# A change to a kernel

A Trainium2 kernel in Tile. Each change is traced through the code before it is run; then its result is given, and at the end why.

## The inputs

From the reference program:

~~~python
D_MODEL = 1024
BATCH = 1
SEQ = 1024
DEPTH = 1
CHUNK = 64
DN_HEADS = 4
DN_DK = 128
DN_DV = 128
DN_CONV = 4
SG_GROUPS = 4
SG_GROUP_DIM = 128
SG_BLOCK = 128
FFN_DIM = 2816
FFN_CONV = 3
LN_EPS = 1e-5
RMS_EPS = 1e-6
L2_EPS = 1e-6
DEEPNORM_ALPHA = (2 * DEPTH) ** 0.25
DEEPNORM_BETA = (8 * DEPTH) ** -0.25
QK_W = DN_HEADS * DN_DK
V_W = DN_HEADS * DN_DV
SG_W = SG_GROUPS * SG_GROUP_DIM
IN_SPLIT_SIZES = (2 * QK_W + V_W, V_W, DN_HEADS, DN_HEADS, 2 * SG_W, 2 * D_MODEL)
IN_COLS = sum(IN_SPLIT_SIZES)
kernel_name = "hybrid_deltanet_spatialgate_convffn_deepnorm"
_first_inputs = setup_inputs
_narrow_inputs = setup_inputs
~~~

The reference program's inputs, by name, type and shape:

~~~text
x: float32 [1, 1024, 1024]
w_in: float32 [1, 1024, 5128]
conv_qkv: float32 [1, 4, 1536]
a_log: float32 [1, 4]
dt_bias: float32 [1, 4]
dn_norm_w: float32 [1, 128]
w_branch_a: float32 [1, 512, 1024]
sg_ln_g: float32 [1, 512]
sg_ln_b: float32 [1, 512]
w_spatial: float32 [1, 4, 128, 128]
b_spatial: float32 [1, 4, 128]
w_branch_b: float32 [1, 512, 1024]
w_out: float32 [1, 1024, 1024]
ln1_g: float32 [1, 1024]
ln1_b: float32 [1, 1024]
w_up: float32 [1, 1024, 5632]
conv_ffn: float32 [1, 3, 5632]
w_down: float32 [1, 2816, 1024]
ln2_g: float32 [1, 1024]
ln2_b: float32 [1, 1024]
~~~

## The kernel

This version passes the check below. Parts that the changes do not touch are left out, as marked.

~~~python
from contextlib import ExitStack
import concourse.bass as bass
import concourse.tile as tile
from concourse import mybir
from concourse.masks import make_identity
from concourse._compat import with_exitstack
F32 = mybir.dt.float32
F32R = mybir.dt.float32r
I32 = mybir.dt.int32
U8 = mybir.dt.uint8
AF = mybir.ActivationFunctionType
ALU = mybir.AluOpType
AX = mybir.AxisListType
P = 128
S = 1024
D = 1024
KT = D // P
NT = S // P
H = 4
FF = 2816
NF = FF // P
BS = 16
LEVELS = (16, 32, 64)
ALPHA = 2.0 ** 0.25
T512, T128, TTR = 0.216, 0.218, 0.109
LAT = {"t0": 11.22, "dt": 7.2, "gm": 3.62, "qkv": 4.02, "mv": 10.2, "mvh": 2.33, "mv2": 1.06, "solve": 15.4, "x": 1.04, "xt": 2.34, "r": 0.38,
       "u": 1.24, "s": 0.46, "fin": 7.14}
Q0, K0, V0, Z0, BETA0, U0, SV0, GA0, GB0 = 0, 512, 1024, 1536, 2048, 2056, 2568, 3080, 4104
@with_exitstack
def trunk(ctx: ExitStack, tc: tile.TileContext, x, w_in, conv_qkv, a_log, dt_bias, dn_norm_w, w_branch_a,
          sg_ln_g, sg_ln_b, w_spatial, b_spatial, w_branch_b, w_out, ln1_g, ln1_b, w_up, conv_ffn, w_down,
          ln2_g, ln2_b, out):
    nc = tc.nc
    sb = ctx.enter_context(tc.tile_pool(name="sb", bufs=1))
    ps = ctx.enter_context(tc.tile_pool(name="ps", bufs=1, space=bass.MemoryType.PSUM))
    count = [0]
    BUFS = {"xh": 4, "wr": 2, "wh": 2, "wl": 2, "y8": 10, "ob": 8}
    def name(tag):
        count[0] += 1
        return f"{tag}_{count[0]}"
    def tl(tag, shape, dt=F32, bufs=None):
        n = name(tag)
        return sb.tile([P] + list(shape), dt, tag=tag, name=n, bufs=bufs or BUFS.get(tag, 1))
    def pm():
        n = name("mm")
        return ps.tile([P, 1024], F32, tag="mm", name=n, bufs=2)
    def pq():
        n = name("sm")
        return ps.tile([P, 512], F32, tag="sm", name=n, bufs=4)
    SLOTS = ["gm", "zz", "dd", "dd", "kv", "kv", "xx", "xx"]
    def slot(tag, dt=F32):
        return tl(tag, [1040], dt, bufs=2 if tag in ("dd", "kv", "xx") else 1)
    def v3(ap, n):
        return ap.rearrange("p (a b) -> p a b", a=n)
    def bc(ap, n):
        return ap.unsqueeze(1).broadcast_to([P, n, ap.shape[-1]])
    def bl(ap, n):
        return ap.unsqueeze(2).broadcast_to([P, ap.shape[1], n])
    pool_lo = [True]
    def split(hi, lo, src, eng=nc.vector):
        nc.scalar.copy(hi, src)
        eng.tensor_tensor(out=lo, in0=src, in1=hi.bitcast(F32), op=ALU.subtract)
    TERMS = ((0, 0), (0, 1), (1, 0))
    xin = x[0].rearrange("(t p) d -> t p d", p=P)
    xr = []
    wsrc = w_in[0].rearrange("(k p) c -> p k c", p=P)
    wvr = []
    bdr = tl("bdr", [KT, 8])
    for t in range(NT):
        xt = tl("y8", [D])
        nc.sync.dma_start(xt, xin[t])
        xr.append(xt)
        if t == 1:
            nc.sync.dma_start(bdr, wsrc[:, :, BETA0:BETA0 + 8])
            for i in range(4):
                wv = tl("ob", [1024])
                for j in range(2):
                    nc.sync.dma_start(wv[:, 512 * j:512 * j + 512], wsrc[:, 2 * i + j, SV0:SV0 + 512])
                wvr.append(wv)
    ident = sb.tile([P, P], F32, tag="ident", name="ident")
    make_identity(nc, ident)
    triM = sb.tile([P, P], F32, tag="triM", name="triM")
    nc.gpsimd.memset(triM, 1.0)
    nc.gpsimd.affine_select(out=triM, in_=triM, pattern=[[1, P]], compare_op=ALU.is_ge, fill=0.0, base=0,
                            channel_multiplier=-1)
    triS = sb.tile([P, P], F32, tag="triS", name="triS")
    nc.gpsimd.memset(triS, 1.0)
    nc.gpsimd.affine_select(out=triS, in_=triS, pattern=[[1, P]], compare_op=ALU.is_ge, fill=0.0, base=-1,
                            channel_multiplier=-1)
    setup = tl("y8", [1024])
    lowS = setup[:, 896:1024]
    nc.gpsimd.memset(lowS, 1.0)
    nc.gpsimd.affine_select(out=lowS, in_=lowS, pattern=[[-1, P]], compare_op=ALU.is_ge, fill=0.0, base=-1,
                            channel_multiplier=1)
    lowR = sb.tile([P, P], F32R, tag="lowR", name="lowR")
    nc.vector.tensor_copy(lowR, lowS)
    lowF = lowR.bitcast(F32)
    nhalf = sb.tile([P, 16], F32, tag="nhalf", name="nhalf")
    nc.gpsimd.memset(nhalf, -0.5)
    pexp = sb.tile([P, 2, 4], F32, tag="pexp", name="pexp")
    nc.gpsimd.memset(pexp[:, 0], 0.5)
    nc.gpsimd.memset(pexp[:, 1], -0.5)
    cqr = setup[:, 512:640]
    nc.sync.dma_start(cqr[:48], conv_qkv[0].rearrange("k (t p) -> (k t) p", p=P))
    cfr = v3(setup[:, 640:896], 2)
    nc.sync.dma_start(cfr[:66], conv_ffn[0].rearrange("k (t p) -> (k t) p", p=P).rearrange("(a b) p -> b a p", a=2))
    wsr = v3(setup[:, 0:512], 4)
    nc.sync.dma_start(wsr, w_spatial[0].rearrange("g p q -> p g q"))
    bsb = tl("bsb", [4, P])
    nc.sync.dma_start(bsb, b_spatial[0].partition_broadcast(P))
    dnw = tl("dnw", [1])
    nc.sync.dma_start(dnw, dn_norm_w[0].rearrange("(p o) -> p o", o=1))
    alb = tl("alb", [2, H])
    nc.sync.dma_start(alb[:, 0], a_log[0].partition_broadcast(P))
    nc.sync.dma_start(alb[:, 1], dt_bias[0].partition_broadcast(P))
    sgp = tl("y8", [2, 512])
    nc.sync.dma_start(sgp[:, 0], sg_ln_g[0].partition_broadcast(P))
    nc.sync.dma_start(sgp[:, 1], sg_ln_b[0].partition_broadcast(P))
    xT = [[tl("xh", [KT, 512], F32R) for _ in range(2)] for _ in range(2)]
    def transpose_in(src, dst, t):
        half, off = divmod(t * P, 512)
        for g in range(2):
            pt = pq()
            for j in range(4):
                nc.tensor.transpose(pt[:, j * P:(j + 1) * P], src[:, (4 * g + j) * P:(4 * g + j + 1) * P], ident)
            split(dst[0][half][:, 4 * g:4 * g + 4, off:off + P], dst[1][half][:, 4 * g:4 * g + 4, off:off + P], v3(pt, 4))
    masks = {}
    blkR = sb.tile([P, P], F32R, tag="blkR", name="blkR")
    blkF = blkR.bitcast(F32)
    blkS = sb.tile([P, P], U8, tag="blkS", name="blkS")
    dmod = sb.tile([P, BS], F32, tag="dmod", name="dmod")
    def level_masks():
        setup2 = tl("wh", [1024])
        it_r, it_c, xor = (setup2[:, i * P:(i + 1) * P].bitcast(I32) for i in range(3))
        xorf, mtmp = setup2[:, 384:512], setup2[:, 512:640]
# ... lines 136 to 140 left out
        bint = setup2[:, 643:646].bitcast(I32)
        for n, k in enumerate(LEVELS):
            nc.vector.tensor_scalar(out=bint[:, n:n + 1], in0=it_r[:, 0:1], scalar1=k.bit_length() - 1, scalar2=1,
                                    op0=ALU.logical_shift_right, op1=ALU.bitwise_and)
# ... lines 145 to 148 left out
        nc.vector.tensor_tensor(out=blkS, in0=blkF, in1=triS, op=ALU.mult)
        nc.vector.tensor_reduce(out=dmod, in_=ident.rearrange("p (b i) -> p i b", i=BS), axis=AX.X, op=ALU.add)
        yield
        for n, k in enumerate(LEVELS):
            m = sb.tile([P, P], U8, tag=f"mk{k}", name=f"mk{k}")
            nc.vector.tensor_scalar(out=mtmp, in0=xorf, scalar1=float(k), scalar2=None, op0=ALU.is_ge)
            nc.vector.scalar_tensor_tensor(out=m, in0=xorf, scalar=float(2 * k), in1=mtmp, op0=ALU.is_lt, op1=ALU.mult)
            masks[k, "pair"] = m
            m = sb.tile([P, P], mybir.dt.bfloat16, tag=f"mt{k}", name=f"mt{k}")
            nc.vector.tensor_scalar(out=mtmp, in0=lowI, scalar1=bits[:, n:n + 1], scalar2=None, op0=ALU.mult)
            nc.vector.tensor_tensor(out=rest, in0=lowI, in1=mtmp, op=ALU.subtract)
            nc.vector.scalar_tensor_tensor(out=m, in0=triM, scalar=bits[:, n:n + 1], in1=rest, op0=ALU.mult, op1=ALU.add)
            masks[k, "tri"] = m
            yield
    wv_t = [[slot(SLOTS[i + 4 * j], F32R) for i in range(4)] for j in range(2)]
    def vproj(pp, t, ks, terms):
        half, off = divmod(t * P, 512)
        for k in ks:
            for a, b in terms:
                st = xT[a][half][:, k, off:off + P]
                mv = v3(wv_t[b][k // 2], 2)[:, k % 2]
                for i in range(2):
                    nc.tensor.matmul(pp[:, 512 * i:512 * i + 260], st, mv[:, 260 * i:260 * i + 260],
                                     start=(k, a, b) == (0, 0, 0), stop=(k, a, b) == (KT - 1, 1, 0))
    def rstd_of(var, n, eps, scale=1.0):
        r = tl("rstd", [16], bufs=4)
        nc.gpsimd.tensor_scalar(out=r[:, :n], in0=var, scalar1=scale, scalar2=eps, op0=ALU.mult, op1=ALU.add)
        nc.gpsimd.tensor_tensor(out=r[:, :n], in0=r[:, :n], in1=nhalf[:, :n], op=ALU.pow)
        return r
    vn = [tl("ob", [NT, P]) for _ in range(4)]
    bdl = tl("bdl", [NT, 8])
    with tc.manual_schedule(engines={mybir.EngineType.Activation, mybir.EngineType.DVE, mybir.EngineType.PE}):
# ... lines 181 to 209 left out
        def post_a(t, pab):
# ... lines 211 to 222 left out
            return t, vt, rs
        def post_b(t, vt, rs):
            for g in range(4):
                nc.vector.scalar_tensor_tensor(out=vn[g][:, t], in0=vt[:, g * P:(g + 1) * P], scalar=rs[:, 0:1],
                                               in1=sgp[:, 1, g * P:(g + 1) * P], op0=ALU.mult, op1=ALU.add)
# ... lines 228 to 244 left out
    gg, t0, t1, t2, t3 = (gtmp[:, 32 * i:32 * i + 32].rearrange("p (c h) -> p c h", c=NT) for i in range(5))
# ... lines 246 to 274 left out
    pt = pq()
# ... lines 276 to 278 left out
    pt = pq()
    for i in range(2):
        nc.tensor.transpose(pt[:, 66 * i:66 * i + 66], cfr[:66, i], ident[:66, :66])
    cf = tl("cf", [3, 2 * NF])
# ... lines 283 to 286 left out
    pt = pq()
# ... lines 288 to 290 left out
    nc.scalar.copy(wsT, v3(pt, 4))
    def load_w(*srcs):
        raw = tl("wr", [1024])
        hi = tl("wh", [1024], F32R)
        lo = tl("wl", [1024], F32R)
        a = srcs[0].shape[1]
        nc.sync.dma_start(v3(raw, a), srcs[0])
        if pool_lo[0]:
            nc.scalar.copy(hi, raw)
            nc.gpsimd.tensor_tensor(out=lo, in0=raw, in1=hi.bitcast(F32), op=ALU.subtract)
        else:
            split(hi, lo, raw)
        return v3(hi, a), v3(lo, a)
    def proj_half(pp, w, act, half, nk=KT, wcol=0):
        n = 0
        for a, b in TERMS:
            for k in range(nk):
                nc.tensor.matmul(pp[:, half * 512:(half + 1) * 512], w[a][:, k, wcol:wcol + P], act[b][half][:, k],
                                 start=n == 0, stop=n == 3 * nk - 1)
                n += 1
                yield T512
    def proj(c0):
        w = load_w(wsrc[:, :, c0:c0 + P])
        pp = pm()
        for half in range(2):
            yield from proj_half(pp, w, xT, half)
        return pp
    def run(gen):
        while True:
            try:
                next(gen)
            except StopIteration as e:
                return e.value
    def conv(pp, dst, taps):
        n = len(taps)
        nc.scalar.activation(dst, pp, AF.Copy, scale=taps[n - 1])
        for s in range(1, n):
            nc.vector.scalar_tensor_tensor(out=dst[:, s:], in0=pp[:, :S - s], scalar=taps[n - 1 - s], in1=dst[:, s:],
                                           op0=ALU.mult, op1=ALU.add)
    qkvt, zt = {}, {}
    def qkv(h):
        for ci in (4 + h, h, 8 + h):
            pp = yield from proj(ci * P)
            t = tl("y8", [S])
            conv(pp, t, [cq[:, j, ci:ci + 1] for j in range(4)])
            nc.scalar.activation(t, t, AF.Silu)
            qkvt[h, ci // 4] = t
    def ztile(h):
        pp = yield from proj(Z0 + h * P)
        t = tl("y8", [S])
        nc.scalar.activation(t, pp, AF.Silu)
        zt[h] = t
    ob = []
    def sgu(g):
        pp = yield from proj(U0 + g * P)
# ... lines 346 to 354 left out
        hi = tl("ob", [2, 512], F32R)
        lo = tl("ob", [2, 512], F32R)
        split(hi, lo, v3(u, 2))
        ob.append((hi, lo))
    def branch(o, w, wcol):
        pp = pm()
        for half in range(2):
            n = 0
            for a, b in TERMS:
                for k in range(4):
                    nc.tensor.matmul(pp[:, half * 512:(half + 1) * 512], w[a][:, k, wcol:wcol + P], o[k][b][:, half],
                                     start=n == 0, stop=n == 11)
                    n += 1
                    yield T512
        return pp
    def gate(c0):
        pp = yield from proj(c0)
        s = tl("y8", [S])
        nc.scalar.activation(s, pp, AF.Sigmoid)
        return s
    wb = w_branch_b[0].rearrange("(k p) c -> p k c", p=P)
    wa = w_branch_a[0].rearrange("(k p) c -> p k c", p=P)
    hraw = []
    wmix = [None]
    def mixed_b(d):
        s = yield from gate(GB0 + d * P)
        if d % 2 == 0:
            wmix[0] = load_w(wb[:, :, d * P:(d + 2) * P])
        pp = yield from branch(ob, wmix[0], (d % 2) * P)
        nc.vector.tensor_tensor(out=s, in0=s, in1=pp, op=ALU.mult)
        hraw.append(s)
# ... lines 386 to 388 left out
    def prep(h, hf):
        c0 = 4 * hf
        def ch(t, c):
            return t[:, (c0 + c) * P:(c0 + c + 1) * P]
# ... lines 393 to 395 left out
        for i, src in enumerate((ghi, glo)):
# ... lines 397 to 399 left out
        pd = pq()
# ... lines 401 to 403 left out
        AT, LT = v3(dd[:, 0:512], 4), v3(dd[:, 512:1024], 4)
# ... lines 405 to 408 left out
        pd = pq()
# ... lines 410 to 419 left out
        ss = tl("ss", [8], bufs=2)
        Z = v3(zz[:, 512 * hf:512 * hf + 512], 4)
# ... lines 422 to 452 left out
        LB = xx[:, 0:1024].rearrange("p (c t i) -> p c t i", c=4, t=BS)
# ... lines 454 to 494 left out
        x16, tmp = ld[:, 0], ld[:, 2]
# ... lines 496 to 543 left out
        st = None
# ... lines 545 to 586 left out
    def fin(h):
        for hf in range(2):
# ... lines 589 to 592 left out
            Z = v3(zz[:, 512 * hf:512 * hf + 512], 4)
# ... lines 594 to 609 left out
    for h in range(4):
        for g in (scan(h), fin(h), prep(h, 0), prep(h, 1)):
            streams.append([g, LAT["t0"]])
    def done(h):
        return (h, 0) in finned and (h, 1) in finned
    fillers = []
    for h in range(4):
        fillers.append((qkv(h), lambda h=h: h < 2 or done(h - 2)))
        fillers.append((ztile(h), lambda h=h: h == 0 or (h, 2) in qkvt))
# ... lines 619 to 623 left out
        fillers.append((mixed_b(d), lambda d=d: len(ob) == 4 and done(2) and (d < 2 or (3, 1) in prepped)))
    now, current = 0.0, None
    while streams or fillers or current:
        moved = False
        for s in streams:
# ... lines 629 to 636 left out
            cost, lat = step
            if lat is None:
                continue
            now += cost
            s[1] = now + lat
            moved = True
            break
        if moved:
            continue
        if current is None:
            for f in fillers:
                if f[1]():
                    current = f
                    fillers.remove(f)
                    break
        if current is not None:
            step = next(current[0], None)
            if step is None:
                current = None
            else:
                now += step
            continue
        now += 0.1
    oraw = zt
    pool_lo[0] = False
    oa = []
    for h in range(4):
        hi = slot(SLOTS[2 * h], F32R)
        lo = slot(SLOTS[2 * h + 1], F32R)
        hi, lo = hi[:, :1024], lo[:, :1024]
        split(hi, lo, oraw[h])
        oa.append((v3(hi, 2), v3(lo, 2)))
    for d in range(len(hraw), 8):
        run(mixed_b(d))
    wo = []
    wosrc = w_out[0].rearrange("(k p) c -> k p c", p=P)
    def load_wo(tags):
        k = len(wo)
        raw = tl("wr", [1024])
        nc.sync.dma_start(raw, wosrc[k])
        if tags[0] == "ob":
            hi = tl("ob", [1024], F32R)
            lo = tl("ob", [1024], F32R)
        else:
            hi = slot(tags[0], F32R)
            lo = slot(tags[1], F32R)
        split(hi[:, :1024], lo[:, :1024], raw)
        wo.append((hi, lo))
    hT = None
    sA = [run(gate(GA0))]
    for d in range(8):
        if d < 7:
            sA.append(run(gate(GA0 + (d + 1) * P)))
        if d % 2 == 0:
            w = load_w(wa[:, :, d * P:(d + 2) * P])
        if d in (1, 2, 3, 4):
            load_wo(("ob", "ob"))
        pp = run(branch(oa, w, (d % 2) * P))
        nc.vector.tensor_tensor(out=sA[d], in0=sA[d], in1=pp, op=ALU.mult)
        nc.vector.tensor_tensor(out=hraw[d], in0=hraw[d], in1=sA[d], op=ALU.add)
    hT = [[tl("xh", [KT, 512], F32R) for _ in range(2)] for _ in range(2)]
    for d in range(8):
        for half in range(2):
            split(hT[0][half][:, d], hT[1][half][:, d], hraw[d][:, 512 * half:512 * half + 512])
    for k in range(4):
        load_wo((SLOTS[2 * k], SLOTS[2 * k + 1]))
    lnp = [tl("y8", [D]) for _ in range(2)]
    nc.scalar.dma_start(lnp[0], ln1_g[0].partition_broadcast(P))
    nc.scalar.dma_start(lnp[1], ln1_b[0].partition_broadcast(P))
    y = []
    for m in range(NT):
        yt = tl("y8", [D])
        nc.scalar.dma_start(yt, xin[m])
        y.append(yt)
    def ln_half(yt, st6, i):
        nc.vector.bn_stats(st6[:, 6 * i:6 * i + 6], yt[:, 512 * i:512 * i + 512])
    def ln_stats(st6):
        mv2 = tl("mv2", [4], bufs=4)
        nc.vector.bn_aggr(mv2[:, 0:2], st6)
        return mv2, rstd_of(mv2[:, 1:2], 1, 1e-5)
    def ln_apply(yt, stats, gp, bp, dst=None):
        mv2, rs = stats
        nc.vector.scalar_tensor_tensor(out=yt, in0=yt, scalar=mv2[:, 0:1], in1=gp, op0=ALU.subtract, op1=ALU.mult)
        for i in range(2):
            hs = slice(512 * i, 512 * i + 512)
            nc.vector.scalar_tensor_tensor(out=yt[:, hs], in0=yt[:, hs], scalar=rs[:, 0:1], in1=bp[:, hs], op0=ALU.mult,
                                           op1=ALU.add)
            if dst is not None:
                nc.sync.dma_start(dst[:, hs], yt[:, hs])
    def wout_part(pp, m, ks):
        half, off = divmod(m * P, 512)
        for nh in range(2):
            for k in ks:
                for i, (a, b) in enumerate(TERMS):
                    nc.tensor.matmul(pp[:, nh * 512:(nh + 1) * 512], hT[a][half][:, k, off:off + P],
                                     wo[k][b][:, nh * 512:(nh + 1) * 512], start=k == 0 and i == 0,
                                     stop=k == 7 and i == 2)
    x1T = [[None, None], [None, None]]
    def wout_end(pp, m):
        nc.vector.scalar_tensor_tensor(out=y[m], in0=y[m], scalar=ALPHA, in1=pp, op0=ALU.mult, op1=ALU.add)
        st6 = tl("st6", [12], bufs=2)
        for i in range(2):
            ln_half(y[m], st6, i)
        ln_apply(y[m], ln_stats(st6), lnp[0], lnp[1])
    def to_x1(m):
        half = m // 4
        if x1T[0][half] is None:
            for i in range(2):
                x1T[i][half] = tl("xh", [KT, 512], F32R)
        transpose_in(y[m], x1T, m)
    pp0, pp1 = pm(), pm()
    wout_part(pp0, 0, range(0, 4))
    wout_part(pp1, 1, range(0, 4))
    wout_part(pp0, 0, range(4, 8))
    wout_part(pp1, 1, range(4, 8))
    wout_end(pp0, 0)
    wout_end(pp1, 1)
    for m in range(2, NT):
        pp = pm()
        wout_part(pp, m, range(8))
        wout_end(pp, m)
        if m == 4:
            for i in range(4):
                to_x1(i)
    for m in range(4, NT):
        to_x1(m)
    upsrc = w_up[0].rearrange("(k p) c -> p k c", p=P)
    dnsrc = w_down[0].rearrange("(f p) c -> f p c", p=P)
    groups = [[2 * g, 2 * g + 1] for g in range(NF // 2 - 2)] + [[NF - 4, NF - 3, NF - 2, NF - 1]]
    count_f = [0]
    def ffn_up(f):
        wA = load_w(upsrc[:, :, f * P:(f + 1) * P])
        wB = load_w(upsrc[:, :, (NF + f) * P:(NF + f + 1) * P])
        pa, pb = pm(), pm()
        if f == 0:
            for half in range(2):
                run(proj_half(pa, wA, x1T, half))
                run(proj_half(pb, wB, x1T, half))
        else:
            for pp, w in ((pa, wA), (pb, wB)):
                for half in range(2):
                    run(proj_half(pp, w, x1T, half))
        ta, tb = tl("y8", [S]), tl("y8", [S])
        conv(pa, ta, [cf[:, i, f:f + 1] for i in range(3)])
        nc.scalar.activation(ta, ta, AF.Silu)
        conv(pb, tb, [cf[:, i, NF + f:NF + f + 1] for i in range(3)])
        nc.vector.tensor_tensor(out=ta, in0=ta, in1=tb, op=ALU.mult)
        i = count_f[0]
        count_f[0] += 2
        fh = slot(SLOTS[i % 8], F32R)
        fl = slot(SLOTS[(i + 1) % 8], F32R)
        split(fh[:, :S], fl[:, :S], ta)
        raw = tl("wr", [1024])
        hi = tl("ob", [1024], F32R)
        lo = tl("ob", [1024], F32R)
        nc.sync.dma_start(raw, dnsrc[f])
        split(hi, lo, raw)
        return (fh, fl), (hi, lo)
    def ffn_down(g, parts):
        last = g == len(groups) - 1
        outv = out[0].rearrange("(t p) d -> t p d", p=P)
        n_k = len(parts)
        if last:
            lt = tl("xh", [4, 1024])
            nc.scalar.dma_start(lt[:, 0], ln2_g[0].partition_broadcast(P))
            nc.scalar.dma_start(lt[:, 1], ln2_b[0].partition_broadcast(P))
        def product(m, nh):
            pd = pq()
            n = 0
            for f, wd in parts:
                for a, b in TERMS:
                    nc.tensor.matmul(pd, f[a][:, m * P:(m + 1) * P], wd[b][:, nh * 512:(nh + 1) * 512],
                                     start=n == 0, stop=n == 3 * n_k - 1)
                    n += 1
            ys = y[m][:, nh * 512:(nh + 1) * 512]
            if g == 0:
                nc.vector.scalar_tensor_tensor(out=ys, in0=ys, scalar=ALPHA, in1=pd, op0=ALU.mult, op1=ALU.add)
            else:
                nc.vector.tensor_tensor(out=ys, in0=ys, in1=pd, op=ALU.add)
        def normed(m):
            nc.vector.tensor_tensor(out=y[m], in0=y[m], in1=lt[:, 0], op=ALU.mult)
            for i in range(2):
                hs = slice(512 * i, 512 * i + 512)
                nc.gpsimd.tensor_tensor(out=y[m][:, hs], in0=y[m][:, hs], in1=lt[:, 1, hs], op=ALU.add)
                nc.sync.dma_start(outv[m][:, hs], y[m][:, hs])
        if not last:
            for m in range(NT):
                for nh in range(2):
                    product(m, nh)
            return
        with tc.manual_schedule(engines={mybir.EngineType.DVE}):
            for m in range(NT):
                st6 = tl("st6", [12], bufs=2)
                product(m, 0)
                ln_half(y[m], st6, 0)
                if m == NT - 1:
                    normed(m - 1)
                product(m, 1)
                ln_half(y[m], st6, 1)
                mv2, rs = ln_stats(st6)
                if m < NT - 1:
                    nc.gpsimd.tensor_tensor(out=mv2[:, 2:3], in0=mv2[:, 0:1], in1=rs[:, 0:1], op=ALU.mult)
                    nc.gpsimd.tensor_scalar(out=mv2[:, 2:3], in0=mv2[:, 2:3], scalar1=-1.0, scalar2=None, op0=ALU.mult)
                    nc.scalar.activation(y[m], y[m], AF.Identity, bias=mv2[:, 2:3], scale=rs[:, 0:1])
                    if m:
                        normed(m - 1)
                else:
                    ln_apply(y[m], (mv2, rs), lt[:, 0], lt[:, 1], outv[m])
    pending = None
    for g, fl in enumerate(groups):
        parts = []
        for j, f in enumerate(fl):
            parts.append(ffn_up(f))
            if j == 0 and pending is not None:
                ffn_down(g - 1, pending)
        pending = parts
    ffn_down(len(groups) - 1, pending)
_INS = ["x", "w_in", "conv_qkv", "a_log", "dt_bias", "dn_norm_w", "w_branch_a", "sg_ln_g", "sg_ln_b", "w_spatial",
        "b_spatial", "w_branch_b", "w_out", "ln1_g", "ln1_b", "w_up", "conv_ffn", "w_down", "ln2_g", "ln2_b"]
_OUTS = [((1, 1024, 1024), "float32")]
def kernel(**inputs):
    import numpy as _np
    import concourse.bacc as _bacc
    import concourse.tile as _tile
    from concourse import mybir as _mybir
    from concourse.bass_utils import run_bass_kernel_spmd as _run
    nc = _bacc.Bacc("TRN2", target_bir_lowering=False, num_devices=1)
    arrays, args = {}, []
    for name in _INS:
        a = _np.ascontiguousarray(inputs[name])
        arrays[f"in_{name}_dram"] = a
        args.append(nc.dram_tensor(f"in_{name}_dram", a.shape, _mybir.dt.from_np(a.dtype), kind="ExternalInput").ap())
    for i, (shape, dtype) in enumerate(_OUTS):
        dt = _mybir.dt.from_np(_np.dtype(dtype))
        args.append(nc.dram_tensor(f"out_{i}_dram", shape, dt, kind="ExternalOutput").ap())
    with _tile.TileContext(nc) as tc:
        trunk(tc, *args)
    r = _run(nc, [arrays], core_ids=[0])
    return r.results[0]["out_0_dram"]
~~~

## The check

Each version is built for the chip and then run in the instruction-level simulator with its race detector on. The run must end, and the outputs must be finite and agree with the reference within bounds. A version can fail by a data race, a semaphore race, a deadlock, NaN or inf, wrong values, a read of memory that it has not written, or a refusal by the build. The simulator fills memory that was never written with NaN and refuses most reads of bytes that still belong to an earlier tile. Tile gives a tile its slot at its first write; tiles of one tag take their slots in the order in which the code first writes them, while other ready work may be reordered; a deadlock over slots is found when the kernel is built.

## Change 1, to the kernel above

~~~diff
--- before.py
+++ after.py
@@ -31,8 +31,20 @@
           sg_ln_g, sg_ln_b, w_spatial, b_spatial, w_branch_b, w_out, ln1_g, ln1_b, w_up, conv_ffn, w_down,
           ln2_g, ln2_b, out):
     nc = tc.nc
-    sb = ctx.enter_context(tc.tile_pool(name="sb", bufs=1))
+    keep = ctx.enter_context(tc.tile_pool(name="keep", bufs=1))
+    dr = ctx.enter_context(tc.tile_pool(name="dr", bufs=1, space=bass.MemoryType.DRAM))
+    phase = {}
+    def enter(what, **kw):
+        s = ExitStack()
+        phase[what] = s
+        return s.enter_context(tc.tile_pool(name=what, bufs=1, reuse_waits="tile", **kw))
+    ra = ctx.enter_context(tc.tile_pool(name="ra", bufs=1))
     ps = ctx.enter_context(tc.tile_pool(name="ps", bufs=1, space=bass.MemoryType.PSUM))
+    big = enter("big")
+    sb = enter("sb", side="right")
+    act = enter("act")
+    KEEP = {"rstd", "mv2", "st6", "cf"}
+    POOL_OF = {"xh": big, "y8": act, "wr": ra, "wh": ra, "wl": ra}
     count = [0]
     BUFS = {"xh": 4, "wr": 2, "wh": 2, "wl": 2, "y8": 10, "ob": 8}
     def name(tag):
@@ -40,7 +52,8 @@
         return f"{tag}_{count[0]}"
     def tl(tag, shape, dt=F32, bufs=None):
         n = name(tag)
-        return sb.tile([P] + list(shape), dt, tag=tag, name=n, bufs=bufs or BUFS.get(tag, 1))
+        pool = keep if tag in KEEP else POOL_OF.get(tag, sb)
+        return pool.tile([P] + list(shape), dt, tag=tag, name=n, bufs=bufs or BUFS.get(tag, 1))
     def pm():
         n = name("mm")
         return ps.tile([P, 1024], F32, tag="mm", name=n, bufs=2)
@@ -77,7 +90,7 @@
                 for j in range(2):
                     nc.sync.dma_start(wv[:, 512 * j:512 * j + 512], wsrc[:, 2 * i + j, SV0:SV0 + 512])
                 wvr.append(wv)
-    ident = sb.tile([P, P], F32, tag="ident", name="ident")
+    ident = keep.tile([P, P], F32, tag="ident", name="ident")
     make_identity(nc, ident)
     triM = sb.tile([P, P], F32, tag="triM", name="triM")
     nc.gpsimd.memset(triM, 1.0)
@@ -95,7 +108,7 @@
     lowR = sb.tile([P, P], F32R, tag="lowR", name="lowR")
     nc.vector.tensor_copy(lowR, lowS)
     lowF = lowR.bitcast(F32)
-    nhalf = sb.tile([P, 16], F32, tag="nhalf", name="nhalf")
+    nhalf = keep.tile([P, 16], F32, tag="nhalf", name="nhalf")
     nc.gpsimd.memset(nhalf, -0.5)
     pexp = sb.tile([P, 2, 4], F32, tag="pexp", name="pexp")
     nc.gpsimd.memset(pexp[:, 0], 0.5)
@@ -694,18 +707,22 @@
         pp = run(branch(oa, w, (d % 2) * P))
         nc.vector.tensor_tensor(out=sA[d], in0=sA[d], in1=pp, op=ALU.mult)
         nc.vector.tensor_tensor(out=hraw[d], in0=hraw[d], in1=sA[d], op=ALU.add)
-    hT = [[tl("xh", [KT, 512], F32R) for _ in range(2)] for _ in range(2)]
+    hT = [tl("xh", [2, KT, 2 * P], F32R) for _ in range(4)]
     for d in range(8):
-        for half in range(2):
-            split(hT[0][half][:, d], hT[1][half][:, d], hraw[d][:, 512 * half:512 * half + 512])
+        for i in range(4):
+            split(hT[i][:, 0, d], hT[i][:, 1, d], hraw[d][:, 256 * i:256 * i + 256])
     for k in range(4):
         load_wo((SLOTS[2 * k], SLOTS[2 * k + 1]))
-    lnp = [tl("y8", [D]) for _ in range(2)]
+    lnp = [tl("wh", [D]) for _ in range(2)]
     nc.scalar.dma_start(lnp[0], ln1_g[0].partition_broadcast(P))
     nc.scalar.dma_start(lnp[1], ln1_b[0].partition_broadcast(P))
+    phase["act"].close()
+    act = [enter("act0"), enter("act1")]
+    def y8_tile(shape, dt, part):
+        return act[part].tile([P] + list(shape), dt, tag="y8", name=name("y8"), bufs=(4, 6)[part])
     y = []
     for m in range(NT):
-        yt = tl("y8", [D])
+        yt = y8_tile([D], F32, m >= 4)
         nc.scalar.dma_start(yt, xin[m])
         y.append(yt)
     def ln_half(yt, st6, i):
@@ -724,26 +741,72 @@
             if dst is not None:
                 nc.sync.dma_start(dst[:, hs], yt[:, hs])
     def wout_part(pp, m, ks):
-        half, off = divmod(m * P, 512)
+        pair, off = divmod(m * P, 2 * P)
         for nh in range(2):
             for k in ks:
                 for i, (a, b) in enumerate(TERMS):
-                    nc.tensor.matmul(pp[:, nh * 512:(nh + 1) * 512], hT[a][half][:, k, off:off + P],
+                    nc.tensor.matmul(pp[:, nh * 512:(nh + 1) * 512], hT[pair][:, a, k, off:off + P],
                                      wo[k][b][:, nh * 512:(nh + 1) * 512], start=k == 0 and i == 0,
                                      stop=k == 7 and i == 2)
-    x1T = [[None, None], [None, None]]
+    yd = dr.tile([NT, P, D], F32, tag="yd", name="yd")
+    fd = dr.tile([NF, P, S], F32, tag="fd", name="fd")
     def wout_end(pp, m):
         nc.vector.scalar_tensor_tensor(out=y[m], in0=y[m], scalar=ALPHA, in1=pp, op0=ALU.mult, op1=ALU.add)
         st6 = tl("st6", [12], bufs=2)
         for i in range(2):
             ln_half(y[m], st6, i)
         ln_apply(y[m], ln_stats(st6), lnp[0], lnp[1])
-    def to_x1(m):
-        half = m // 4
-        if x1T[0][half] is None:
-            for i in range(2):
-                x1T[i][half] = tl("xh", [KT, 512], F32R)
-        transpose_in(y[m], x1T, m)
+        nc.scalar.dma_start(yd[m], y[m])
+    H0, H1 = slice(0, 512), slice(512, 1024)
+    B = {}
+    def new_b(i, pool, tag, bufs):
+        B[i] = pool.tile([P, 2, 4, 512], F32R, tag=tag, name=name(tag), bufs=bufs)
+    def to_b(i, m, row):
+        cols = slice((m % 4) * P, (m % 4) * P + P)
+        pt = pq()
+        for j in range(4):
+            nc.tensor.transpose(pt[:, j * P:(j + 1) * P], row[:, j * P:(j + 1) * P], ident)
+        split(B[i][:, 0, :, cols], B[i][:, 1, :, cols], v3(pt, 4))
+    trow = {}
+    def row_sums(m, eng1, eng3, into):
+        b11, b21, b12, b22 = y[m - 4][:, H0], y[m - 4][:, H1], y[m][:, H0], y[m][:, H1]
+        t1, t2, t3, t4 = b11, into[:, H1], into[:, H0], b21
+        for eng, o, p, q in ((eng1, t1, b12, b11), (eng3, t3, b22, b12), (eng1, t2, b22, t1), (eng1, t4, b21, t2)):
+            eng.tensor_tensor(out=o, in0=p, in1=q, op=ALU.subtract)
+        trow[m] = {5: t1, 6: t2, 7: t3, 4: t4}
+    upsrc = w_up[0].rearrange("(k p) c -> p k c", p=P)
+    rb = None
+    n_op, n_wq = [0], [0]
+    def new_op():
+        i = n_op[0] % 9
+        n_op[0] += 1
+        if i < 2 or i > 6:
+            return tl("wl" if i < 2 else "wh", [2, 512], F32R)
+        return rb.tile([P, 2, 512], F32R, tag="op", name=name("op"), bufs=5)
+    def new_raw():
+        i = n_wq[0] % 4
+        n_wq[0] += 1
+        return tl("wr", [1024]) if i < 2 else rb.tile([P, 1024], F32, tag="wq", name=name("wq"), bufs=2)
+    G = {}
+    def up_load(g):
+        raws = []
+        for c in (g, NF + g):
+            w = new_raw()
+            nc.sync.dma_start(v3(w, KT), upsrc[:, :, c * P:(c + 1) * P])
+            raws.append(w)
+        a, b = raws
+        G[g] = {"src": {1: a[:, H0], 2: a[:, H1], 4: b[:, H1]}, "a21": b[:, H0], "op": {}}
+    def up_sums(g):
+        s = G[g]["src"]
+        s1, s2, s4, s3 = (rs.tile([P, 512], F32, tag="ss", name=name("ss"), bufs=6) for _ in range(4))
+        for o, a, b, op in ((s1, G[g]["a21"], s[4], ALU.add), (s2, s1, s[1], ALU.subtract),
+                            (s4, s[2], s2, ALU.subtract), (s3, s[1], G[g]["a21"], ALU.subtract)):
+            nc.gpsimd.tensor_tensor(out=o, in0=a, in1=b, op=op)
+        s.update({5: s1, 6: s2, 3: s4, 7: s3})
+    def up_op(g, i):
+        op = new_op()
+        split(op[:, 0], op[:, 1], G[g]["src"][i])
+        G[g]["op"][i] = op
     pp0, pp1 = pm(), pm()
     wout_part(pp0, 0, range(0, 4))
     wout_part(pp1, 1, range(0, 4))
@@ -756,101 +819,317 @@
         wout_part(pp, m, range(8))
         wout_end(pp, m)
         if m == 4:
+            new_b(1, big, "xh", 4)
+            new_b(2, big, "xh", 4)
             for i in range(4):
-                to_x1(i)
-    for m in range(4, NT):
-        to_x1(m)
-    upsrc = w_up[0].rearrange("(k p) c -> p k c", p=P)
-    dnsrc = w_down[0].rearrange("(f p) c -> f p c", p=P)
-    groups = [[2 * g, 2 * g + 1] for g in range(NF // 2 - 2)] + [[NF - 4, NF - 3, NF - 2, NF - 1]]
-    count_f = [0]
-    def ffn_up(f):
-        wA = load_w(upsrc[:, :, f * P:(f + 1) * P])
-        wB = load_w(upsrc[:, :, (NF + f) * P:(NF + f + 1) * P])
-        pa, pb = pm(), pm()
-        if f == 0:
-            for half in range(2):
-                run(proj_half(pa, wA, x1T, half))
-                run(proj_half(pb, wB, x1T, half))
+                to_b(1, i, y[i][:, H0])
+                to_b(2, i, y[i][:, H1])
+            up_load(0)
+            up_op(0, 1)
+            up_op(0, 2)
+        if m == 6:
+            new_b(3, big, "xh", 4)
+            to_b(3, 4, y[4][:, H1])
+            to_b(3, 5, y[5][:, H1])
+            to_b(3, 6, y[6][:, H1])
+            for i in (4, 5, 6):
+                row_sums(i, nc.gpsimd, nc.gpsimd, y[i])
+    phase["sb"].close()
+    rb = ctx.enter_context(tc.tile_pool(name="rb", bufs=1, side="right", reuse_waits="tile"))
+    rs = enter("rs", side="right")
+    right = enter("right", side="right")
+    new_b(5, big, "xh", 4)
+    for i in (6, 7):
+        new_b(i, right, "xh2", 2)
+    def block_product(pp, a, b, first=False):
+        n = 0
+        for i, j in TERMS:
+            for k in range(4):
+                nc.tensor.matmul(pp, a[:, i, k * P:(k + 1) * P], b[:, j, k], start=first and n == 0, stop=n == 11,
+                                 skip_group_check=not first)
+                n += 1
+    def up_product(g, i):
+        s = G[g]
+        if "x" not in s:
+            xz = pm()
+            s["x"], s["z"] = xz[:, H0], xz[:, H1]
+        if i == 2:
+            s["y"] = pq()
+        bank = {3: "z", 5: "z", 2: "y"}.get(i, "x")
+        first = bank not in s.setdefault("begun", set())
+        s["begun"].add(bank)
+        block_product(s[bank], s["op"].pop(i), B[i], first)
+    left = None
+    def tmp(tag, n, bufs=1):
+        return left.tile([P, n], F32, tag=tag, name=name(tag), bufs=bufs)
+    def conv3(src, dst, f):
+        nc.scalar.activation(dst, src, AF.Copy, scale=cf[:, 2, f:f + 1])
+        for s in (1, 2):
+            nc.vector.scalar_tensor_tensor(out=dst[:, s:], in0=src[:, :S - s], scalar=cf[:, 2 - s, f:f + 1],
+                                           in1=dst[:, s:], op0=ALU.mult, op1=ALU.add)
+    def plus(out, a, b, op=ALU.add):
+        nc.vector.tensor_tensor(out=out, in0=a, in1=b, op=op)
+    def conv_a(g):
+        s = G[g]
+        s["ta"] = tmp("ta", S, 2)
+        conv3(s["ca"], s["ta"], g)
+        nc.scalar.activation(s["ta"], s["ta"], AF.Silu)
+    def get(s, key, n):
+        if key not in s:
+            s[key] = tmp(key, n)
+        return s[key]
+    def up_post(g, i):
+        s = G[g]
+        if i == 1:
+            nc.scalar.copy(get(s, "p0", 512), s["x"])
+        elif i == 2:
+            plus(get(s, "ca", S)[:, H0], s["y"], s["p0"])
+        elif i == 5:
+            if g == 0:
+                plus(get(s, "mid", 512), s["z"], s["p3"], ALU.subtract)
+            else:
+                nc.scalar.copy(get(s, "mid", 512), s["z"])
+        elif i == 6:
+            nc.scalar.copy(get(s, "p1", 512), s["x"])
+            if g == 0:
+                plus(get(s, "ca", S)[:, H1], s["z"], s["p1"])
+        elif i == 3:
+            if g == 0:
+                s["p3"] = tmp("tb", S)[:, H0]
+                nc.scalar.copy(s["p3"], s["z"])
+            else:
+                plus(get(s, "ca", S)[:, H1], s["z"], s["p1"])
+        elif i == 7:
+            plus(get(s, "cb", S)[:, H1], s["x"], s["mid"])
+        elif i == 4:
+            cb = s["cb"]
+            nc.scalar.copy(cb[:, H0], s["x"])
+            tb = tmp("tb", S)
+            conv3(cb, tb, NF + g)
+            plus(s["ta"], s["ta"], tb, ALU.mult)
+            nc.sync.dma_start(fd[g], s["ta"])
+    order = [(0, 1), (0, 2), (1, 1), (1, 2), (0, 3), (0, 5), (0, 6), (0, 7), (0, 4), (1, 5), (1, 6), (1, 3), (1, 7),
+             (1, 4)]
+    for g in range(2, NF):
+        order += [(g, i) for i in (1, 5, 6, 3, 7, 2, 4)]
+    LEAD = 6
+    at = {}
+    for g in range(1, NF):
+        if g >= 2:
+            at.setdefault(("sums", 7 * g - 10 if g > 2 else 5), []).append(g)
+            at.setdefault(("load", 7 * g - 13 if g > 2 else 4), []).append(g)
+    up_load(1)
+    up_op(1, 1)
+    up_op(1, 2)
+    up_sums(0)
+    row_sums(7, nc.vector, nc.gpsimd, y8_tile([D], F32, 1))
+    for g, i in order[4:LEAD]:
+        up_op(g, i)
+    up_product(0, 1)
+    up_product(0, 2)
+    to_b(3, 7, y[7][:, H1])
+    for i in (5, 6, 7, 4):
+        if i == 4:
+            phase["act1"].close()
+            new_b(4, enter("right2", side="right"), "xh3", 1)
+        for m in range(4, NT):
+            to_b(i, m, trow[m][i])
+        if i == 5:
+            up_product(1, 1)
+            up_product(1, 2)
+    phase["act0"].close()
+    left = enter("left")
+    for pos, (g, i) in enumerate(order):
+        if pos + LEAD < len(order):
+            up_op(*order[pos + LEAD])
+        if pos == 2:
+            up_sums(1)
+        for g2 in at.get(("sums", pos), ()):
+            up_sums(g2)
+        for g2 in at.get(("load", pos), ()):
+            up_load(g2)
+        if pos >= 4:
+            up_product(g, i)
+        if (g, i) == (1, 2):
+            continue
+        up_post(g, i)
+        if (g, i) == (1, 3):
+            up_post(1, 2)
+        if (g, i) in ((0, 6), (1, 3)) or (g > 1 and i == 2):
+            conv_a(g)
+    for what in ("left", "right2", "right", "rs", "big"):
+        phase[what].close()
+    dn = ctx.enter_context(tc.tile_pool(name="dn", bufs=1, reuse_waits="tile"))
+    NJ = NF // 2
+    dnsrc = w_down[0].rearrange("(j two p) c -> two p j c", two=2, p=P)
+    outv = out[0].rearrange("(t p) d -> t p d", p=P)
+    BLOCK = {"b11": (0, H0), "b12": (0, H1), "b21": (1, H0), "b22": (1, H1)}
+    FBLOCK = {11: (0, H0), 12: (1, H0), 21: (0, H1), 22: (1, H1)}
+    def plane(tag, dt=F32):
+        return dn.tile([P, NJ, 512], dt, tag=tag, name=name(tag))
+    tt, b12, b22, b21, sa = (plane(t) for t in ("tt", "b12", "b22", "b21", "sa"))
+    y = [dn.tile([P, D], F32, tag="y", name=name("y"), bufs=8) for _ in range(NT)]
+    lt = dn.tile([P, 2, 1024], F32, tag="lt", name="lt")
+    def load_plane(dst, block, c0, c1):
+        two, hs = BLOCK[block]
+        nc.sync.dma_start(dst[:, c0:c1], dnsrc[two][:, c0:c1, hs])
+    early = [lambda d=d, b=b, c=c: load_plane(d, b, *c) for c in ((0, 3), (3, 6), (6, 9), (9, NJ))
+             for d, b in ((tt, "b11"), (b12, "b12"))]
+    later = [lambda c=c: load_plane(b22, "b22", *c) for c in ((0, 4), (4, 8), (8, NJ))]
+    later += [lambda c=c: load_plane(b21, "b21", *c) for c in ((0, 4), (4, 8), (8, NJ))]
+    PRODS = (1, 5, 6, 3, 2, 7)
+    steps = [(p, j) for p in PRODS for j in range(NJ)]
+    raw = {}
+    FOF = {1: (11,), 5: (21, 22), 6: (11,), 3: (12,), 2: (12,), 7: (11, 21)}
+    def dn_load(p, j):
+        t = new_raw()
+        for i, q in enumerate(FOF[p]):
+            odd, hs = FBLOCK[q]
+            nc.sync.dma_start(t[:, 512 * i:512 * i + 512], fd[2 * j + odd][:, hs])
+        if p == 1:
+            two, hs = BLOCK["b11"]
+            nc.sync.dma_start(t[:, H1], dnsrc[two][:, j, hs])
+        raw[p, j] = t
+    def sub(eng, o, a, b, op=ALU.subtract):
+        eng.tensor_tensor(out=o, in0=a, in1=b, op=op)
+    def dn_left(p, j):
+        t = raw[p, j]
+        if p == 5:
+            sub(nc.gpsimd, sa[:, j], t[:, H0], t[:, H1], ALU.add)
+        elif p == 6:
+            sub(nc.gpsimd, sa[:, j], sa[:, j], t[:, H0])
+        elif p == 3:
+            sub(nc.gpsimd, sa[:, j], t[:, H0], sa[:, j])
+        elif p == 7:
+            sub(nc.gpsimd, t[:, H0], t[:, H0], t[:, H1])
+    def dn_right(p, j):
+        eng = (nc.gpsimd, nc.vector)[j % 2]
+        if p == 5:
+            sub(eng, tt[:, j], b12[:, j], tt[:, j])
+        elif p == 6:
+            sub(eng, tt[:, j], b22[:, j], tt[:, j])
+        elif p == 4:
+            sub(eng, tt[:, j], b21[:, j], tt[:, j])
+        elif p == 7:
+            sub(eng, b12[:, j], b22[:, j], b12[:, j])
+    ops = {}
+    def dn_ops(p, j):
+        t = raw.pop((p, j))
+        a = t[:, H0] if p in (1, 2, 7) else sa[:, j]
+        b = {1: t[:, H1], 5: tt[:, j], 6: tt[:, j], 3: b22[:, j], 2: b21[:, j], 7: b12[:, j]}[p]
+        pair = []
+        for src in (a, b):
+            op = new_op()
+            split(op[:, 0], op[:, 1], src)
+            pair.append(op)
+        ops[p, j] = pair
+    X = [pq() for _ in range(4)]
+    zz2 = [pm() for _ in range(2)]
+    Z = [zz2[i // 2][:, (i % 2) * 512:(i % 2) * 512 + 512] for i in range(4)]
+    def dn_product(p, j):
+        banks = Z if p in (5, 3, 2) else X
+        first = p in (1, 5, 2)
+        a, b = ops.pop((p, j))
+        for m in range(4):
+            for n, (u, v) in enumerate(TERMS):
+                nc.tensor.matmul(banks[m], a[:, u, m * P:(m + 1) * P], b[:, v], start=first and j == 0 and n == 0,
+                                 stop=j == NJ - 1 and n == 2, skip_group_check=not first)
+    seen = set()
+    def one_to_y(bank, m, hs):
+        ys = y[m][:, hs]
+        if (m, hs.start) in seen:
+            nc.vector.tensor_tensor(out=ys, in0=ys, in1=bank, op=ALU.add)
         else:
-            for pp, w in ((pa, wA), (pb, wB)):
-                for half in range(2):
-                    run(proj_half(pp, w, x1T, half))
-        ta, tb = tl("y8", [S]), tl("y8", [S])
-        conv(pa, ta, [cf[:, i, f:f + 1] for i in range(3)])
-        nc.scalar.activation(ta, ta, AF.Silu)
-        conv(pb, tb, [cf[:, i, NF + f:NF + f + 1] for i in range(3)])
-        nc.vector.tensor_tensor(out=ta, in0=ta, in1=tb, op=ALU.mult)
-        i = count_f[0]
-        count_f[0] += 2
-        fh = slot(SLOTS[i % 8], F32R)
-        fl = slot(SLOTS[(i + 1) % 8], F32R)
-        split(fh[:, :S], fl[:, :S], ta)
-        raw = tl("wr", [1024])
-        hi = tl("ob", [1024], F32R)
-        lo = tl("ob", [1024], F32R)
-        nc.sync.dma_start(raw, dnsrc[f])
-        split(hi, lo, raw)
-        return (fh, fl), (hi, lo)
-    def ffn_down(g, parts):
-        last = g == len(groups) - 1
-        outv = out[0].rearrange("(t p) d -> t p d", p=P)
-        n_k = len(parts)
-        if last:
-            lt = tl("xh", [4, 1024])
-            nc.scalar.dma_start(lt[:, 0], ln2_g[0].partition_broadcast(P))
-            nc.scalar.dma_start(lt[:, 1], ln2_b[0].partition_broadcast(P))
-        def product(m, nh):
-            pd = pq()
-            n = 0
-            for f, wd in parts:
-                for a, b in TERMS:
-                    nc.tensor.matmul(pd, f[a][:, m * P:(m + 1) * P], wd[b][:, nh * 512:(nh + 1) * 512],
-                                     start=n == 0, stop=n == 3 * n_k - 1)
-                    n += 1
-            ys = y[m][:, nh * 512:(nh + 1) * 512]
-            if g == 0:
-                nc.vector.scalar_tensor_tensor(out=ys, in0=ys, scalar=ALPHA, in1=pd, op0=ALU.mult, op1=ALU.add)
-            else:
-                nc.vector.tensor_tensor(out=ys, in0=ys, in1=pd, op=ALU.add)
-        def normed(m):
-            nc.vector.tensor_tensor(out=y[m], in0=y[m], in1=lt[:, 0], op=ALU.mult)
-            for i in range(2):
-                hs = slice(512 * i, 512 * i + 512)
-                nc.gpsimd.tensor_tensor(out=y[m][:, hs], in0=y[m][:, hs], in1=lt[:, 1, hs], op=ALU.add)
-                nc.sync.dma_start(outv[m][:, hs], y[m][:, hs])
-        if not last:
-            for m in range(NT):
-                for nh in range(2):
-                    product(m, nh)
-            return
-        with tc.manual_schedule(engines={mybir.EngineType.DVE}):
-            for m in range(NT):
-                st6 = tl("st6", [12], bufs=2)
-                product(m, 0)
-                ln_half(y[m], st6, 0)
-                if m == NT - 1:
-                    normed(m - 1)
-                product(m, 1)
-                ln_half(y[m], st6, 1)
-                mv2, rs = ln_stats(st6)
-                if m < NT - 1:
-                    nc.gpsimd.tensor_tensor(out=mv2[:, 2:3], in0=mv2[:, 0:1], in1=rs[:, 0:1], op=ALU.mult)
-                    nc.gpsimd.tensor_scalar(out=mv2[:, 2:3], in0=mv2[:, 2:3], scalar1=-1.0, scalar2=None, op0=ALU.mult)
-                    nc.scalar.activation(y[m], y[m], AF.Identity, bias=mv2[:, 2:3], scale=rs[:, 0:1])
-                    if m:
-                        normed(m - 1)
-                else:
-                    ln_apply(y[m], (mv2, rs), lt[:, 0], lt[:, 1], outv[m])
-    pending = None
-    for g, fl in enumerate(groups):
-        parts = []
-        for j, f in enumerate(fl):
-            parts.append(ffn_up(f))
-            if j == 0 and pending is not None:
-                ffn_down(g - 1, pending)
-        pending = parts
-    ffn_down(len(groups) - 1, pending)
+            seen.add((m, hs.start))
+            nc.vector.scalar_tensor_tensor(out=ys, in0=ys, scalar=ALPHA, in1=bank, op0=ALU.mult, op1=ALU.add)
+    st = [dn.tile([P, 12], F32, tag="stl", name=name("stl"), bufs=8) for _ in range(NT)]
+    def dn_post(p):
+        for row, hs, done in {1: ((0, H0, 0),), 5: ((1, H1, 0),), 6: ((0, H1, 0),), 3: ((0, H1, 1),),
+                              2: ((0, H0, 1),), 7: ((1, H1, 1),)}[p]:
+            for m in range(4):
+                one_to_y((Z if p in (5, 3, 2) else X)[m], 4 * row + m, hs)
+                if done:
+                    ln_half(y[4 * row + m], st[4 * row + m], hs.start // 512)
+    def normed(m):
+        nc.vector.tensor_tensor(out=y[m], in0=y[m], in1=lt[:, 0], op=ALU.mult)
+        for i in range(2):
+            hs = slice(512 * i, 512 * i + 512)
+            nc.gpsimd.tensor_tensor(out=y[m][:, hs], in0=y[m][:, hs], in1=lt[:, 1, hs], op=ALU.add)
+            nc.sync.dma_start(outv[m][:, hs], y[m][:, hs])
+    def finish(m):
+        mv2, rs = ln_stats(st[m])
+        if m < NT - 1:
+            nc.gpsimd.tensor_tensor(out=mv2[:, 2:3], in0=mv2[:, 0:1], in1=rs[:, 0:1], op=ALU.mult)
+            nc.gpsimd.tensor_scalar(out=mv2[:, 2:3], in0=mv2[:, 2:3], scalar1=-1.0, scalar2=None, op0=ALU.mult)
+            nc.scalar.activation(y[m], y[m], AF.Identity, bias=mv2[:, 2:3], scale=rs[:, 0:1])
+            normed(m)
+        else:
+            ln_apply(y[m], (mv2, rs), lt[:, 0], lt[:, 1], outv[m])
+    n_load = [0]
+    def load_more():
+        if n_load[0] < len(steps):
+            dn_load(*steps[n_load[0]])
+            n_load[0] += 1
+    NR, NS, NO = 7, 5, 3
+    for i in range(4):
+        load_more()
+    early.pop(0)()
+    early.pop(0)()
+    for p, j in steps[:NO]:
+        dn_ops(p, j)
+    load_more()
+    load_more()
+    for m in range(NT):
+        nc.scalar.dma_start(y[m], yd[m])
+    nc.scalar.dma_start(lt[:, 0], ln2_g[0].partition_broadcast(P))
+    nc.scalar.dma_start(lt[:, 1], ln2_b[0].partition_broadcast(P))
+    hiW = loW = hiA = loA = None
+    res = []
+    for n, (p, j) in enumerate(steps):
+        if n + NO < len(steps):
+            dn_ops(*steps[n + NO])
+        if n + NS < len(steps):
+            dn_left(*steps[n + NS])
+        if p != 7 and n + NS < len(steps) and steps[n + NS][0] in (5, 6):
+            dn_right(*steps[n + NS])
+        if p == 3:
+            dn_right(7, j)
+        if p == 2:
+            dn_right(4, j)
+        load_more()
+        if early:
+            early.pop(0)()
+        elif later:
+            later.pop(0)()
+        if p == 7:
+            if j == 0:
+                asrc = plane("sa")
+                for c0, c1 in ((0, 4), (4, 8), (8, NJ)):
+                    nc.sync.dma_start(asrc[:, c0:c1],
+                                      fd.rearrange("(j two) p c -> two p j c", two=2)[1][:, c0:c1, H1])
+                hiW, loW = plane("b22", F32R), plane("b21", F32R)
+            if j < 6:
+                for jj in range(2 * j, min(2 * j + 2, NJ)):
+                    split(hiW[:, jj], loW[:, jj], tt[:, jj])
+            if j == 7:
+                hiA, loA = plane("tt", F32R), plane("b12", F32R)
+            if j >= 7:
+                ms = slice((j - 7) * P, (j - 6) * P)
+                split(hiA[:, :, ms], loA[:, :, ms], asrc[:, :, ms])
+        dn_product(p, j)
+        if j == NJ - 1:
+            dn_post(p)
+            if p == 2:
+                for m in range(4):
+                    finish(m)
+    for m in range(4):
+        for j in range(NJ):
+            for n, (u, v) in enumerate(TERMS):
+                nc.tensor.matmul(X[m], (hiA, loA)[u][:, j, m * P:(m + 1) * P], (hiW, loW)[v][:, j], start=False,
+                                 stop=j == NJ - 1 and n == 2, skip_group_check=True)
+        one_to_y(X[m], 4 + m, H0)
+        ln_half(y[4 + m], st[4 + m], 0)
+        finish(4 + m)
 _INS = ["x", "w_in", "conv_qkv", "a_log", "dt_bias", "dn_norm_w", "w_branch_a", "sg_ln_g", "sg_ln_b", "w_spatial",
         "b_spatial", "w_branch_b", "w_out", "ln1_g", "ln1_b", "w_up", "conv_ffn", "w_down", "ln2_g", "ln2_b"]
 _OUTS = [((1, 1024, 1024), "float32")]
~~~

### Trace

**1. Hunks in order.**
- Pools: `sb` becomes `keep`, `dr` (DRAM), `ra`, `big`, `sb` (right side) and `act`. `tl` routes by tag.
- `ident` and `nhalf` move to `keep`.
- `hT` becomes four `[2, KT, 256]` tiles, `lnp` moves to `wh`, and `act` is replaced by `act0`/`act1`.
- `wout_part` re-indexes `hT`; `yd` and `fd` appear in DRAM; helpers for a seven-product block scheme are added.
- The FFN is rewritten: up-projection over PSUM x/z/y banks, pools `rb`, `rs`, `right`, `right2`, `left`, then `dn` for the down-projection.

**2. Do closed pools leave dangling users?** After `phase["sb"].close()`, `tl` is called with `wl`, `wh`, `wr`, `st6`, `mv2` and `rstd`, all in `ra` or `keep`. `cf` is in `KEEP`. `act1` closes before `act0`, the reverse of opening; the last closes run `left`, `right2`, `right`, `rs`, `big`, which is stack order on each side. No late name reaches `sb`.

**3. hT and y8.** `hT[i]` takes 2·8·256·4 = 16 KiB, as `xT` did. For m=5, `divmod(640, 256)` gives pair 2, offset 128, and the split of `hraw[d][:, 512:768]` filled it. At m=4 `new_b(1)` and `new_b(2)` replace `hT[0]` and `hT[1]` (rows 0 to 3, traced). At m=6 `new_b(3)` replaces `hT[2]` (m=4,5). `new_b(5)` follows m=7. `lnp` holds both `wh` slots until m=7; operand number 7, the first to want `wh`, is made at pos 1. Consistent.

**4. Space, FFN-up with `left` open.** In bytes: keep 512+64+544+256+128+128 = 1632; ra 24576; big 65536; left (ta 8192, p0 2048, ca 4096, mid 2048, p1 2048, tb 4096, cb 4096) 26624; rb 28672, rs 12288, right 32768, right2 16384. The sum is 208480 against about 208 KiB. The Trainium skill's SBUF page gives about 208 KiB usable. Earlier, with act0+act1 and without right2 and left: 1632+24576+65536+40960+73728 = 206432. Down: five planes 112640, y 32768, lt 8192, stl 512, plus 1632+24576+28672 = 208992. All fit, by about 4 KB.

**5. In-place row sums.** For m=4..6 `into` is `y[m]`, so t3 overwrites b12 and t2 overwrites b22. The tuple runs t1 (b12−b11), t3 (b22−b12), t2 (b22−t1), t4 (b21−t2); each overwritten operand has had its last use. Was B22 captured first? `to_b(3, 4..6, ...)` precedes the sums at m=6. For m=7 `to_b(3, 7, ...)` comes after `row_sums(7, ...)`, which looks wrong; but `into` there is a fresh `y8_tile`, so `y[7][:, H1]` is intact. `yd[m]` is stored in `wout_end`, before any overwrite. `to_b(1)` and `to_b(2)` read rows 0 to 3 earlier. At i=4 `act1` has closed, yet `trow[m][4]` is b21 in `act0`.

**6. Up algebra.** S1=A21+A22, S2=S1−A11, S4=A12−S2, S3=A11−A21. x accumulates P1, P6, P7, P4; z holds P5 and P3; y holds P2. For g=1 and up: mid=P5, p1=P1+P6, `ca[H1]`=P5+P3+p1, `cb[H1]`=x+mid, `cb[H0]`=x after P4. T4 is B21−T2, so adding P4 is the right sign. For g=0, P3 comes first: p3=z, then mid=z−p3, and `ca[H1]`=z+p1. All four blocks are right.

**7. PSUM bits.** Is a start ever issued on a bank with a live partial sum? x and z are the two halves of a `pm`, one 2 KiB bank each; `begun` sets start once per bank. Per the PSUM page, `first_mm` clears the bits of only its own bank, and a later matmul without it adds where the bit is set. The copies between products are reads ordered by dependencies; they leave the bits alone.

**8. PSUM slots.** Both early groups hold two `pm`; group 2 takes one at pos 14, after group 0's last read at pos 8. y of groups 0 and 1 hold two of four `sm` slots while the `to_b` transposes run. Would a transpose wait for y(0), whose reader writes `ca` in `left`, which waits for `act0`? Only if slots were a strict ring; slots are taken from a free pool, so two remain for transposes. No cycle follows.

**9. Ring tags.** Operand p+6 wants the slot of p−3, whose product is already traced. Raw: group g loads at 7g−13 into group g−2's pair, whose last operand is made at 7g−14; g=2 at pos 4 against pos 2, g=3 at 8 against 7. `ss`, six slots: at 7g−10 the new s4 and s3 replace s1 and s2 of g−1, split at 7g−12 and 7g−11. For g=2 at pos 5: (1,5) at pos 3, (1,6) at pos 4. Last: g=21 loads at 134 and sums at 137, before (21,1) at 141. `sums(1)` at pos 2 precedes (1,5) at 3.

**10. Left temporaries, bufs=1.** p0(1) is written at pos 2, after p0(0) is read at 1, and read at 11 by `up_post(1, 2)`; p0(2) comes at 14. p3 in `tb` is read at 5 and `tb` rewritten at 8. `ca(1)` is first written at 11, after `conv_a(0)` at 6. Nothing is held across its successor.

**11. Down loads and in-place planes.** Six loads precede the loop, and trip n loads n+6 into the slot of n+2, whose operands were split at n−1. `dn_left` at n=6 needs raw 11: loads through 11 are done by then. The last `early` load is at n=5, the first `dn_right(5, 0)` at n=6. b22 arrives at n=6..8 and b21 at 9..11; they are needed at 17 and 41. `sa` for P6 changes at 17+j, after its P5 split at 8+j. `dn_right(7, j)` at 33+j changes b12, used earlier at 6+j; `dn_right(4, j)` at 44+j changes tt, whose P6 split was at 19+j.

**12. Plane reuse.** At n=55 `sa`, `b22`, `b21` are retaken: last reads at 40, 43 and 54. At n=62 `tt` and `b12` are retaken: tt's last split is at j=5, and b12's last, `dn_ops(7, 10)`, is at the top of n=62 itself, before `plane("b12")`. Slices j=7..10 fill all four column blocks of `hiA` and `loA`.

**13. Down sums.** C11 gets P1+P2; (0,H1) gets U1 then P5+P3; (1,H1) gets P5 then U2; (1,H0) gets X with P4 last. `seen` applies ALPHA once per half. Z restarts for P2 after dn_post(3) has read it. `ln_half` runs only when a half is complete, at 3, 2, 7 and the tail.

**14. Operand rules.** GpSimd sums touch SBUF only; each Vector op has one PSUM input; matmul operands are F32R written by `split`. `fd` and `yd` are tiles, so their DMA reads follow the writes by Tile's dependencies. Left-out bodies (fin, level_masks, scan, sgu, post_a) still draw from `sb`, `act`, `ra`, `keep` or `ps`.

**15. Weighing.** No fault stands. The riskiest access is the retaking of `b12` as `loA` at j=7, closed by `dn_ops(*steps[n + NO])` at the top of that same trip. Residual risks are the 4 KB space margins, pool-reuse behaviour and slot order of `sm`. The forecast is a pass.

Verdict before the run: it passes the check (chance of passing: 83 in 100).

### Result

The version passed the check. It also gave the right result on a Trainium2 chip.

## Why change 1 passed

A near version deadlocked:

~~~text
DeadlockException: Deadlock detected!
Tile xh_809_5608 (needed by I-5612, InstTensorCopy from kernel.py::82) is waiting for a slot of tag 'xh' of pool 'big' (bufs=4); all of that tag's slots are held by xh_19_142, xh_20_143, xh_21_144, xh_22_145.
Tile y8_764_5180 (needed by I-5181, InstActivation from kernel.py::394) is waiting for a slot of tag 'y8' of pool 'act0' (bufs=4); all of that tag's slots are held by y8_681_4322, y8_688_4411, y8_705_4516, y8_711_4599.
Tile wh_787_5369 (needed by I-5372, InstTensorCopy from kernel.py::82) is waiting for a slot of tag 'wh' of pool 'ra' (bufs=2); all of that tag's slots are held by wh_766_5183, wh_782_5312.
[cut]
~~~

From that version to this one:

~~~diff
--- before.py
+++ after.py
@@ -43,7 +43,7 @@
     big = enter("big")
     sb = enter("sb", side="right")
-    act = [enter("act0"), enter("act1")]
+    act = enter("act")
     KEEP = {"rstd", "mv2", "st6", "cf"}
-    POOL_OF = {"xh": big, "wr": ra, "wh": ra, "wl": ra}
+    POOL_OF = {"xh": big, "y8": act, "wr": ra, "wh": ra, "wl": ra}
     count = [0]
     BUFS = {"xh": 4, "wr": 2, "wh": 2, "wl": 2, "y8": 10, "ob": 8}
@@ -51,13 +51,5 @@
         count[0] += 1
         return f"{tag}_{count[0]}"
-    n_y8 = [0]
-    def y8_tile(shape, dt=F32, part=None):
-        if part is None:
-            part = n_y8[0] % 10 >= 4
-            n_y8[0] += 1
-        return act[part].tile([P] + list(shape), dt, tag="y8", name=name("y8"), bufs=(4, 6)[part])
     def tl(tag, shape, dt=F32, bufs=None):
-        if tag == "y8":
-            return y8_tile(shape, dt)
         n = name(tag)
         pool = keep if tag in KEEP else POOL_OF.get(tag, sb)
@@ -725,4 +717,8 @@
     nc.scalar.dma_start(lnp[0], ln1_g[0].partition_broadcast(P))
     nc.scalar.dma_start(lnp[1], ln1_b[0].partition_broadcast(P))
+    phase["act"].close()
+    act = [enter("act0"), enter("act1")]
+    def y8_tile(shape, dt, part):
+        return act[part].tile([P] + list(shape), dt, tag="y8", name=name("y8"), bufs=(4, 6)[part])
     y = []
     for m in range(NT):
~~~

The easiest place to break is the tail of the branch mixing. There `hraw` ends as eight live `y8` tiles. `sA.append(run(gate(GA0 + (d + 1) * P)))` makes the next gate before `sA[d]` is last read by the add into `hraw[d]`. Eight plus two is ten, exactly `"y8": 10`. It works only if a new tile may take any freed slot, which the passing version provides: `"y8": act` is one pool until `phase["act"].close()`, and only then do `act0` and `act1` exist, with `y8_tile` given an explicit `part`.

The near version split the ten slots from the start and chose the pool by count, `part = n_y8[0] % 10 >= 4`. Lifetimes do not follow that count, so a tile can be sent to a full pool while the other has room. The message shows the full pool, though not how many slots `act1` had free: `y8_764_5180`, needed by an InstActivation, waits on `act0` with bufs=4, all four held. Likely it is a gate's sigmoid output and the holders are mostly `hraw` tiles; the message does not name them so. The `xh` wait is likely a consequence: the four held tiles, likely `xT`, must stay until the remaining gates have read them, and `hT` needs their slots. The `wh` wait is likely the next weights behind the stuck gate. Tile's build check decides this; the rule of slots per tag and pool comes from the message.

The trace in hindsight. The trace predicted the pass, but never tested the `y8` count before `phase["act"].close()`, the one risk the near version exposes; step 15 put the riskiest access at `b12`. Steps 9, 11 and 12 decided most of the rest, and their positions recount correctly. One step is false: step 2 lists "st6" among tags called through `tl` after `phase["sb"].close()`. The last `tl("st6", ...)` is in `wout_end`, before it; later statistics use `stl` in `dn`. Step 14's "Left-out bodies" sentence rests on unprinted lines, and step 8's free-pool slot order was assumed. The pass settles the build's space, the `sm` order and pool reuse; the separate chip run gave the right result.

To carry over. When one tag's slots are split over two pools, count the live tiles in each pool at the tightest moment: a total that fits exactly in one pool can deadlock when a counter, not lifetime, picks the pool.
